# A change to a kernel

A Trainium2 kernel in raw Bass. Each change is traced through the code before it is run; then its result is given, and at the end why.

## The inputs

From the reference program:

~~~python
D_MODEL = 1024
BATCH = 1
SEQ = 1024
DEPTH = 2
CTX_LEN = 256
GRID_W = 64
HGRN_HEADS = 8
HGRN_HEAD_DIM = D_MODEL // HGRN_HEADS
CHUNK = 64
CONV_WIDTH = 3
FFN_HIDDEN = ((8 * D_MODEL + 3 * 256 - 1) // (3 * 256)) * 256
N_HGRN_LAYERS = (DEPTH + 1) // 2
N_CONV_LAYERS = DEPTH // 2
N_MOD = 6
EPS = 1e-6
F_FLOOR = 1e-6
kernel_name = "hybrid_hgrn2_shortconv_dit_trunk"
_drawn_inputs = setup_inputs
def setup_inputs(seed: int = 0) -> dict:
    key = jax.random.key(seed)
    ks = jax.random.split(key, 16)
    d = D_MODEL
    def nrm(k, shape, scale):
        return scale * jax.random.normal(k, shape, jnp.float32)
    return {
        "x": nrm(ks[0], (BATCH, SEQ, d), 1.0),
        "c": nrm(ks[1], (BATCH, d), 1.0),
        "ctx": nrm(ks[2], (BATCH, CTX_LEN, d), 1.0),
        "c_ctx": nrm(ks[3], (d,), 1.0),
        "ada_w": nrm(ks[4], (DEPTH, d, N_MOD * d), 0.5 * d ** -0.5),
        "ada_b": nrm(ks[5], (DEPTH, N_MOD * d), 0.01),
        "norm_w": 1.0 + nrm(ks[6], (DEPTH, 4, d), 0.05),
        "hgrn_w_in": nrm(ks[7], (N_HGRN_LAYERS, d, 5 * d), d ** -0.5),
        "hgrn_w_out": nrm(ks[8], (N_HGRN_LAYERS, d, d), d ** -0.5),
        "hgrn_gnorm": 1.0 + nrm(ks[9], (N_HGRN_LAYERS, HGRN_HEAD_DIM), 0.05),
        "hgrn_lb": 1.0 + nrm(ks[10], (N_HGRN_LAYERS, HGRN_HEADS * HGRN_HEAD_DIM), 0.5),
        "conv_w_in": nrm(ks[11], (N_CONV_LAYERS, d, 3 * d), d ** -0.5),
        "conv_w": nrm(ks[12], (N_CONV_LAYERS, CONV_WIDTH, d), CONV_WIDTH ** -0.5),
        "conv_w_out": nrm(ks[13], (N_CONV_LAYERS, d, d), d ** -0.5),
        "ffn_w_in": nrm(ks[14], (DEPTH, d, 2 * FFN_HIDDEN), d ** -0.5),
        "ffn_w_out": nrm(ks[15], (DEPTH, FFN_HIDDEN, d), FFN_HIDDEN ** -0.5),
    }
def setup_inputs(seed=0):
    import zlib
    import numpy as np
    out = dict(_drawn_inputs(seed))
    spreads = {}
    factors = {'ctx': 37.297, 'c_ctx': 26.881, 'hgrn_gnorm': 8.731}
    for name, (base, spread) in spreads.items():
        noise = np.random.default_rng([zlib.crc32(name.encode()), seed]).standard_normal(out[name].shape)
        drawn = base * np.exp(spread * noise) if base else spread * noise
        out[name] = __import__('jax').numpy.asarray(drawn.astype(out[name].dtype))
    for name, factor in factors.items():
        out[name] = (out[name] * factor).astype(out[name].dtype)
    return out
~~~

## The kernel

This version passes the check below. Parts that the changes do not touch are left out, as marked.

~~~python
from contextlib import ExitStack
import concourse.bass as bass
from concourse import mybir
F32 = mybir.dt.float32
F32R = mybir.dt.float32r
U8 = mybir.dt.uint8
ACT = mybir.ActivationFunctionType
ALU = mybir.AluOpType
P = 128
D = 1024
KB = D // P
SEQ, CTX = 1024, 256
HALF = 512
GRID_W = 64
HEADS = D // P
FFN = 2816
FFN_GROUPS = FFN // (2 * P)
LAT = SEQ // P
# ... lines 19 to 24 left out
FWD, BWD = 0, 1
# ... lines 26 to 29 left out
G_OUT = HEADS
G_CONV = G_OUT + 4
# ... lines 32 to 35 left out
N_HGRN_OUT = N_HEADS + HEADS * HEAD_PANELS
N_FFN0 = N_HGRN_OUT + KB
N_CONV = N_FFN0 + FFN_GROUPS * 6
N_CONV_OUT = N_CONV + KB * 3
N_FFN1 = N_CONV_OUT + KB
N_PANELS = N_FFN1 + FFN_GROUPS * 6
# ... lines 42 to 51 left out
NSQ = 2 * KB
BY_BLOCK = (0, 1, 5)
AFTER_FFN = (3, 7)
# ... lines 55 to 58 left out
def scan_readers(use):
# ... lines 60 to 69 left out
    if use < U_O:
        return [("state_b", STATE_OPS, STATE_AT[use - U_KVB] - 1)]
    if use < U_BC:
        return [("o_gated", 2, use - U_O)]
# ... lines 74 to 79 stand in the diff
    return t[i] if isinstance(i, int) else t[bass.ds(i, 1)].rearrange("o p n -> (o p) n")
def state_chunks(d):
    if d == FWD:
        return list(range(CHUNKS - 1))
    return list(range(CCH - 1, -1, -1)) + list(range(CHUNKS - 1, CCH, -1))
def build_trunk(nc, x, ctx, cond, ada, ada_bias, norm_w, lb_raw, gnorm, conv_w,
                w_hgrn_in, w_hgrn_out, w_conv_in, w_conv_out, w_ffn_in, w_ffn_out, out):
    base = (nc.sbuf_base + 31) // 32 * 32
    def at(name, kib, shape, dt=F32):
        return nc.alloc_sbuf_tensor_at(name, shape, dt, offset=base + int(kib * 1024))
    h_hi = at("h_hi", 0, [P, KB, SEQ], F32R)
    h_lo = at("h_lo", 32, [P, KB, SEQ], F32R)
    ada_first = at("ada_first", 0, [P, ADA_START, D])
    start_acc = at("start_acc", 184, [P, 2, ADA_START // ADA_GROUP, HALF])
    mix = at("mix", 64, [P, KB, SEQ])
    y = at("y", 64, [P, KB, SEQ])
    w_raw = at("w_raw", 96, [P, 2, D])
    w_hi = at("w_hi", 104, [P, 2, D], F32R)
    w_lo = at("w_lo", 112, [P, 2, D], F32R)
    ada_raw = at("ada_raw", 120, [P, 2, D])
# ... lines 100 to 103 left out
    scaled = at("scaled", 184, [P, 4, HALF])
    modulated = at("modulated", 192, [P, 4, HALF])
    squares = at("squares", 204, [P, 4, HALF])
# ... lines 107 to 138 left out
    def small(name, n):
        t = at(name, small_at[0], [P, n])
        small_at[0] += (4 * n + 31) // 32 * 32 / 1024
        return t
    ones = small("ones", 1)
    zero = small("zero", 1)
    cond_in = small("cond_in", 2 * KB)
    silu_cond = small("silu_cond", 2 * KB)
    bias = small("bias", 12 * KB)
    mods = small("mods", 12 * KB)
    cmods = small("cmods", 2 * KB)
    nw = small("nw", 8 * KB)
    lbr = small("lbr", KB)
    lb_exp = small("lb_exp", 3 * KB)
    lb = small("lb", KB)
    one_minus_lb = small("one_minus_lb", KB)
    gn = small("gn", 1)
    cw = small("cw", 3 * KB)
    in_scale = small("in_scale", 5 * KB)
    out_scale = small("out_scale", 4 * KB)
    var = small("var", KB)
    inv_var = small("inv_var", KB)
    rstd = small("rstd", KB)
# ... lines 162 to 167 stand in the diff
    ctx_mgr = ExitStack()
    with ctx_mgr:
        psum = ctx_mgr.enter_context(nc.psum_tensor("psum", [P, 8 * HALF], F32))
        names = """panel_loaded0 panel_loaded1 w_hi_done panel_split panel_started
            gemm_full gemm_evac ctx_full ctx_evac
# ... lines 173 to 179 stand in the diff
            gate_sig gs_ready o_squared o_gated o_sum_full ovar_done orstd_ready mix_ready mods_ready
            mix_hi mix_split
            hidden_done hidden_hi_done hidden_ready partial_full partial_evac y_zeroed
            conv_done""".split()
        S = {n: ctx_mgr.enter_context(nc.semaphore(n)) for n in names}
# ... lines 185 to 189 left out
        def bank(i, a=0, b=HALF):
            return psum[:, i * HALF + a:i * HALF + b]
# ... lines 192 to 194 left out
        sum_out = [bank(0 if norm in AFTER_FFN else 6, 0, KB) for norm in range(8)]
# ... lines 196 to 199 left out
        def chunk(t, c):
            return t[:, c * P:(c + 1) * P]
        def cols_of(half):
            return slice(half * HALF, (half + 1) * HALF)
# ... lines 204 to 207 left out
        def both(t, first, b):
            one = t[:, 0, first:first + P]
            width = t.shape[2]
            pattern = [list(one.ap[0]), [2 * b, P // (2 * b)], [width + b, 2], [1, b]]
            return bass.AP(tensor=one.tensor, offset=one.offset, ap=pattern)
        Q_HALF, K_HALF = (1, 0), (0, 1)
        def total_of(d, i):
            n = ALL >> i
# ... lines 216 to 221 stand in the diff
            def small_load(dst, src):
                sp.dma_start(dst, src).then_inc(S["small_loaded"], 16)
            def panel(n, slot, src):
                if not (isinstance(n, int) and n < 2):
                    sp.wait_ge(S["panel_split"], n - 1)
                sp.dma_start(w_raw[:, slot, :], src).then_inc(S[f"panel_loaded{slot}"], 16)
            def ada_panel(m, slot):
                if not (isinstance(m, int) and m < 2):
                    sp.wait_ge(S["ada_step"], m * 2 - 2)
                sp.dma_start(ada_raw[:, slot, :], pick(ada, m + ADA_START)).then_inc(S[f"ada_loaded{slot}"], 16)
# ... lines 232 to 287 left out
            with sp.Fori(0, KB // 2) as i:
                for e in range(2):
                    blk = i * 2 + e
                    for j in range(3):
                        panel(blk * 3 + (N_CONV + j), (e + j) % 2, pick(w_conv_in, blk * 3 + j))
                        for a in CONV_ADA[j]:
                            ada_panel(blk * ADA_GROUP + (ADA_GROUP * G_CONV + a), a % 2)
            stream(N_CONV_OUT, KB, w_conv_out)
            ffn_loads(N_FFN1, w_ffn_in[1], w_ffn_out[1])
            for half in range(2):
                for m in range(KB):
                    sp.wait_ge(S["x_updated"], updated(3, m, half))
# ... lines 300 to 302 left out
        def _(pool):
            pool.memset(ones[:, :], 1.0).then_inc(S["consts"], 1)
            pool.memset(zero[:, :], 0.0).then_inc(S["consts"], 1)
# ... lines 306 to 310 left out
            for n, (i, d) in enumerate((i, d) for i in range(LEVELS) for d in (FWD, BWD)):
# ... lines 312 to 314 left out
                                   pattern=[[-2 * b, P // (2 * b)], [0, b]], channel_multiplier=1
                                   ).then_inc(S["masks_f32"], 1)
                pool.wait_ge(S["masks_f32"], 2 * n + 1)
                pool.affine_select(out=m, in_=m, compare_op=ALU.is_ge, fill=0.0,
# ... lines 319 to 333 stand in the diff
                a, b = kb * P, (kb + 1) * P
                pe.matmul(out_ap, w_hi[:, slot, a:b], rhs_hi, start=first, stop=False)
                pe.matmul(out_ap, w_hi[:, slot, a:b], rhs_lo, start=False, stop=False)
                return pe.matmul(out_ap, w_lo[:, slot, a:b], rhs_hi, start=False, stop=last)
            def panel_begin(n):
                pe.wait_ge(S["panel_split"], n + 1)
            def gemm_blocks(n, o, slot, pair, operand_wait=None):
                for half in range(2):
                    dst = bank(2 * pair + half)
                    cols = slice(half * HALF, (half + 1) * HALF)
# ... lines 344 to 346 left out
                    for kb in range(KB):
                        if operand_wait is not None:
                            operand_wait(half, kb)
                        if half == 0 and kb == 0:
                            pe.matmul(dst, w_hi[:, slot, 0:P], h_hi[:, 0, cols], start=True,
                                      stop=False).then_inc(S["panel_started"], 1)
                            pe.matmul(dst, w_hi[:, slot, 0:P], h_lo[:, 0, cols], start=False, stop=False)
                            mm = pe.matmul(dst, w_lo[:, slot, 0:P], h_hi[:, 0, cols], start=False, stop=False)
                        else:
                            mm = products(dst, slot, kb, h_hi[:, kb, cols], h_lo[:, kb, cols],
# ... lines 357 to 360 left out
            def gemm_panel(n, o, slot, pair, operand_wait=None):
                for _ in gemm_blocks(n, o, slot, pair, operand_wait):
                    pass
            def pair_by_halves(n, o, operand_wait):
                for half in range(2):
                    for slot in range(2):
                        dst = bank(2 * half + slot)
                        if half == 0:
                            panel_begin(n + slot)
                        pe.wait_ge(S["gemm_evac"], o + 2 * half + slot + 1)
                        for kb in range(KB):
                            operand_wait(half, slot, kb)
                            rhs_hi, rhs_lo = h_hi[:, kb, cols_of(half)], h_lo[:, kb, cols_of(half)]
                            if kb == 0 and slot == half:
                                pe.matmul(dst, w_hi[:, slot, 0:P], rhs_hi, start=True,
                                          stop=False).then_inc(S["panel_started"], 1)
                                pe.matmul(dst, w_hi[:, slot, 0:P], rhs_lo, start=False, stop=False)
                                mm = pe.matmul(dst, w_lo[:, slot, 0:P], rhs_hi, start=False, stop=False)
# ... lines 379 to 395 stand in the diff
                for c in range(4 * half, 4 * half + 4):
                    mm = pe.matmul(bank(b, (c % 4) * P, (c % 4 + 1) * P), rstd[:, c:c + 1].broadcast_to([P, P]), ident[:, :],
                                   start=True, stop=True)
                mm.then_inc(S["bc_full"], 1)
            def ada_sums(g):
# ... lines 401 to 403 left out
                for j in range(ADA_GROUP):
                    mm = pe.matmul(ada_out[:, j:j + 1], ada_acc[:, j * P:(j + 1) * P], ones[:, :],
                                   start=True, stop=True)
                mm.then_inc(S["ada_summed"], 1)
            pe.sem_inc(S["scan_full"], SCAN_USES)
            pe.sem_inc(S["panel_started"], 1)
# ... lines 410 to 416 stand in the diff
                    for c in range(CCH):
                        mm = pe.matmul(csum_out[:, c:c + 1],
                                       chunk(squares[:, 2 * part + j // 2, :], (j % 2) * CCH + c), ones[:, :],
                                       start=(part == 0 and j == 0 and c == 0), stop=(part == 1 and j == 3),
                                       skip_group_check=True)
# ... lines 422 to 425 left out
            for c in range(CCH):
                mm = pe.matmul(bank(7, c * P, (c + 1) * P), crstd[:, c:c + 1].broadcast_to([P, P]),
                               ident[:, :], start=True, stop=True)
            mm.then_inc(S["cbc_full"], 1)
            for g in range(ADA_START // ADA_GROUP):
                for cond_of in range(2):
                    pe.wait_ge(S["start_step"], 16 * g + 15 + cond_of)
                    for j in range(ADA_GROUP):
                        c = 2 * (ADA_GROUP * g + j) + cond_of
                        mm = pe.matmul(ada_first_out[:, c:c + 1], start_acc[:, cond_of, g, j * P:(j + 1) * P],
                                       ones[:, :], start=True, stop=True)
            mm.then_inc(S["ada_first_done"], 1)
            pe.wait_ge(S["cscaled"], 1)
            def scan_use(hh, use):
                earlier = [u for u in range(use) if u % 2 == use % 2]
                if earlier:
                    for name, per_head, idx in scan_readers(earlier[-1]):
                        pe.wait_ge(S[name], hh * per_head + (credit[name] + idx + 1))
                else:
                    before = [u for u in range(SCAN_USES) if u % 2 == use % 2][-1]
                    for name, per_head, idx in scan_readers(before):
                        pe.wait_ge(S[name], hh * per_head + (credit[name] - per_head + idx + 1))
# ... lines 448 to 508 left out
            def head(gemm_of, parity, scan_of, first=False):
# ... lines 510 to 516 left out
                def steps():
# ... lines 518 to 520 left out
                    for i in range(HEAD_PANELS):
                        wait = (lambda half, kb: pe.wait_ge(S["h_ready"], KB * half + kb + 1)) if first and i == 0 else None
# ... lines 523 to 570 left out
            head(0, 0, None, first=True)
            with pe.Fori(0, HEADS // 2 - 1) as i:
                head(i * 2 + 1, 1, i * 2)
                head(i * 2 + 2, 0, i * 2 + 1)
            head(HEADS - 1, 1, HEADS - 2)
            head(None, 0, HEADS - 1)
# ... lines 577 to 624 stand in the diff
                        broadcast_rstd(norm, 1)
                return wait
            def ffn(f, n0, o0, wait, norm):
                def hidden_panels(n, o, first=0):
                    for j in range(first, FFN_HIDDEN_PANELS):
                        gemm_panel(n + j, o + 2 * j, j % 2, j % 2)
                def out_panels(n, grp, buf):
                    pe.wait_ge(S["hidden_ready"], grp * 4 + (4 * FFN_GROUPS * f + 4))
                    for j in range(FFN_OUT_PANELS):
                        panel_begin(n + j)
                        for m in range(4):
                            for half in range(2):
                                idx = j * 8 + m * 2 + half
                                cols = slice(half * HALF, (half + 1) * HALF)
                                dst = bank(4 + idx % 4)
                                pe.wait_ge(S["partial_evac"], grp * 16 + (16 * FFN_GROUPS * f + idx + 1))
                                for kb in range(2):
                                    a = (kb * 4 + m) * P
                                    mm = pe.matmul(dst, w_hi[:, j, a:a + P], hidden_hi[buf][:, kb, cols],
                                                   start=(kb == 0), stop=False)
                                    if m == 0 and half == 0 and kb == 0:
                                        mm.then_inc(S["panel_started"], 1)
                                    pe.matmul(dst, w_hi[:, j, a:a + P], hidden_lo[buf][:, kb, cols],
                                              start=False, stop=False)
                                    mm = pe.matmul(dst, w_lo[:, j, a:a + P], hidden_hi[buf][:, kb, cols],
                                                   start=False, stop=(kb == 1))
                                mm.then_inc(S["partial_full"], 1)
                def last_out_panels(n, grp, buf):
                    base_f = 16 * FFN_GROUPS * f + 16 * grp
                    pe.wait_ge(S["hidden_ready"], grp * 4 + (4 * FFN_GROUPS * f + 4))
                    for half in range(2):
                        cols = cols_of(half)
                        for j in range(FFN_OUT_PANELS):
                            if half == 0:
                                panel_begin(n + j)
                            for m in range(4):
                                idx = half * 8 + j * 4 + m
                                dst = bank(4 + idx % 4)
                                pe.wait_ge(S["partial_evac"], base_f + idx + 1)
                                for kb in range(2):
                                    a = (kb * 4 + m) * P
                                    mm = pe.matmul(dst, w_hi[:, j, a:a + P], hidden_hi[buf][:, kb, cols],
                                                   start=(kb == 0), stop=False)
                                    if m == 0 and half == j and kb == 0:
                                        mm.then_inc(S["panel_started"], 1)
                                    pe.matmul(dst, w_hi[:, j, a:a + P], hidden_lo[buf][:, kb, cols],
                                              start=False, stop=False)
# ... lines 672 to 683 stand in the diff
                with pe.Fori(0, (FFN_GROUPS - 1) // 2) as i:
                    for e in range(2):
                        hidden_panels(i * 12 + (n0 + 4 + 6 * e), i * 16 + (o0 + 8 + 8 * e))
                        out_panels(i * 12 + (n0 + 8 + 6 * e), i * 2 + e, e)
                last_out_panels(n0 + 6 * FFN_GROUPS - 2, FFN_GROUPS - 1, 0)
            out_projection(N_HGRN_OUT, O_HGRN_OUT, 1, 0, G_OUT)
            next_norm(2)
            ffn(0, N_FFN0, O_FFN0, start_wait(2, NSQ), 3)
            next_norm(4)
            def conv_block(blk, e, first=0):
                for j in range(first, 3):
                    gemm_panel(blk * 3 + (N_CONV + j), blk * 6 + (O_CONV + 2 * j), (e + j) % 2, (e + j) % 2)
                ada_sums(blk + G_CONV)
            pair_by_halves(N_CONV, O_CONV, start_wait(4, 2 * NSQ))
            conv_block(0, 0, 2)
            conv_block(1, 1)
            with pe.Fori(1, KB // 2) as i:
                conv_block(i * 2, 0)
                conv_block(i * 2 + 1, 1)
            out_projection(N_CONV_OUT, O_CONV_OUT, 5, NSQ)
            next_norm(6)
            ffn(1, N_FFN1, O_FFN1, start_wait(6, 3 * NSQ), 7)
        @block.scalar
        def _(act):
# ... lines 708 to 711 left out
            def square_step(norm, j, t):
                m, half = place(norm, j)
                if NSQ * norm + j >= 4:
                    act.wait_ge(S["squares_used"], NSQ * norm + j - 3)
                copy(squares[:, j % 4, :], t[:, m, cols_of(half)], "squares_ready", ACT.Square)
            def root(norm, half):
                c = slice(4 * half, 4 * half + 4)
                act.wait_ge(S["var_done"], 4 * norm + 2 * half + 2)
# ... lines 720 to 725 left out
            act.sem_inc(S["gemm_evac"], 4)
            act.sem_inc(S["ctx_evac"], 1)
            for name in ("scan_evac", "o_squared"):
                act.sem_inc(S[name], credit[name])
# ... lines 730 to 739 left out
            for part in range(2):
                act.wait_ge(S["squares_used"], NSQ - 2 + 2 * part)
# ... lines 742 to 747 left out
            def residual_square(norm, sub, j):
                m, half = place(norm, j)
                act.wait_ge(S["x_updated"], updated(sub, m, half))
# ... lines 751 to 756 left out
            def modulate(norm, inst, scale, shift):
                for half in range(2):
                    for m in range(KB):
                        n = NSQ * inst + KB * half + m
                        act.wait_ge(S["scaled_done"], n + 1)
# ... lines 762 to 881 left out
            act.wait_ge(S["scaled_done"], NSQ)
# ... lines 883 to 912 left out
            def ffn(f, o0, norm):
# ... lines 914 to 921 left out
                act.wait_ge(S["h_ready"], NSQ * (2 + 2 * f))
# ... lines 923 to 960 left out
            split_mix(NSQ, lambda m, half: act.wait_ge(S["conv_done"], 5 + 5 * m + 5), O_CONV_OUT)
# ... lines 962 to 967 left out
        def _(dve):
            V = nc.vector
            def tt(dst, a, b, op, sem):
                V.tensor_tensor(dst, a, b, op).then_inc(S[sem], 1)
            for name in ("scores_evac", "state_f", "state_b", "o_gated", "mix_ready"):
                dve.sem_inc(S[name], credit[name])
            dve.sem_inc(S["hidden_done"], 2)
            dve.sem_inc(S["partial_evac"], 4)
            dve.sem_inc(S["conv_done"], 5)
# ... lines 977 to 981 left out
            tt(e, lbr[:, :], one_layer, ALU.subtract, "params")
            dve.wait_ge(S["masks_f32"], 4 * LEVELS)
            V.tensor_copy(masks[:, :, :], mask_f32[:, :, :]).then_inc(S["gates_done"], 1)
            dve.wait_ge(S["params"], 3)
            V.reciprocal(inv, e).then_inc(S["params"], 1)
# ... lines 987 to 989 left out
            tt(lb[:, :], e, e, ALU.subtract, "params")
            dve.wait_ge(S["params"], 6)
            V.tensor_scalar(one_minus_lb[:, :], lb[:, :], -1.0, 1.0, ALU.mult, ALU.add).then_inc(S["params"], 1)
            dve.wait_ge(S["params"], 7)
# ... lines 994 to 1001 stand in the diff
                V.reciprocal(inv_var[:, c], var[:, c]).then_inc(S["var_done"], 1)
            def make_h(norm, inst):
                def low(half, m):
                    dve.wait_ge(S["h_hi_done"], NSQ * inst + KB * half + m + 1)
                    tt(h_lo[:, m, cols_of(half)], modulated[:, m % 4, :], h_hi[:, m, cols_of(half)],
                       ALU.subtract, "h_ready")
                for half in range(2):
                    dve.wait_ge(S["bc_full"], 2 * norm + half + 1)
                    for m in range(KB):
                        n = NSQ * inst + KB * half + m
                        if n >= 4:
                            dve.wait_ge(S["modulated_done"], n - 3)
                        tt(scaled[:, m % 4, :], xt[:, m, cols_of(half)], bank(bc(norm, half)), ALU.mult, "scaled_done")
                        if m >= 2:
                            low(half, m - 2)
                    low(half, KB - 2)
                    low(half, KB - 1)
                    if norm > 0 and half == 0:
# ... lines 1020 to 1025 stand in the diff
                    for m in range(KB + 1):
                        if m < KB:
                            tt(y[:, m, cols], y[:, m, cols], bank(bc(norm, half)), ALU.mult, "x_updated")
                        if m == 0:
                            continue
                        r = m - 1
                        dve.wait_ge(S["x_updated"], n0 + (2 * r + 1 if r == 0 else 2 * r))
                        V.scalar_tensor_tensor(xt[:, r, cols], y[:, r, cols],
                                               out_scale[:, sub * KB + r:sub * KB + r + 1],
                                               xt[:, r, cols], ALU.mult, ALU.add).then_inc(S["x_updated"], 1)
# ... lines 1036 to 1040 left out
            for g_first in range(ADA_START // ADA_GROUP):
                dve.wait_ge(S[f"ada_first{g_first}"], 16)
                for kb in range(KB):
                    src = ada_first[:, ADA_GROUP * g_first + kb // 2, (kb % 2) * HALF:(kb % 2 + 1) * HALF]
                    for cond_of in range(2):
                        acc = start_acc[:, cond_of, g_first, :]
                        weight = silu_cond[:, 2 * kb + cond_of:2 * kb + cond_of + 1]
                        if kb == 0:
                            V.tensor_scalar(acc, src, weight, None, ALU.mult).then_inc(S["start_step"], 1)
                        else:
                            dve.wait_ge(S["start_step"], 16 * g_first + 2 * kb + cond_of - 1)
                            V.scalar_tensor_tensor(acc, src, weight, acc, ALU.mult, ALU.add
# ... lines 1053 to 1057 left out
            V.tensor_scalar(cvar[:, 0:CCH], csum_out, 1.0 / D, EPS, ALU.mult, ALU.add).then_inc(S["cvar_done"], 1)
            dve.wait_ge(S["cvar_done"], 1)
            V.reciprocal(cvar[:, CCH:2 * CCH], cvar[:, 0:CCH]).then_inc(S["cvar_done"], 1)
# ... lines 1061 to 1068 left out
            def weigh(dst, scale, weights, sem):
                V.scalar_tensor_tensor(dst, scale, 1.0, weights, ALU.add, ALU.mult).then_inc(S[sem], 1)
# ... lines 1071 to 1075 left out
            def ada_rows(g, a):
                dve.wait_ge(S[f"ada_loaded{a % 2}"], g * 32 + 16 * (a // 2 + 1))
                for t in range(2):
# ... lines 1079 to 1081 left out
                    if kb == 0:
                        dve.wait_ge(S["ada_summed"], g + 1)
                        V.tensor_scalar(ada_acc[:, :], src, weight, None, ALU.mult).then_inc(S["ada_step"], 1)
                    else:
                        dve.wait_ge(S["ada_step"], g * 8 + kb)
                        V.scalar_tensor_tensor(ada_acc[:, :], src, weight, ada_acc[:, :],
                                               ALU.mult, ALU.add).then_inc(S["ada_step"], 1)
# ... lines 1089 to 1092 left out
            def head(gemm_of, scan_of):
# ... lines 1094 to 1097 left out
                def q_and_totals(d):
                    V.tensor_tensor(qd[d][:, :], q[:, :], lat(gates[d]), ALU.mult).then_inc(scan_sem[d], 1)
                def decay_level(i):
                    b = 1 << i
                    tot = [total_of(d, i).rearrange("p (n two) -> p n two", two=2) for d in (FWD, BWD)]
                    for part in range(2):
# ... lines 1104 to 1106 left out
                        for d in (FWD, BWD):
                            if part == 0:
                                dve.wait_ge(scan_sem[d], hs * SCAN_STEPS + (1 + 5 * i))
                            n0, n1 = k0 // (2 * b), k1 // (2 * b)
                            kk = halves(k[d][:, k0:k1], b)[:, :, K_HALF[d], :]
                            V.tensor_tensor(kk, kk, tot[d][:, n0:n1, 1 - K_HALF[d]:2 - K_HALF[d]].broadcast_to(
                                [P, n1 - n0, b]), ALU.mult).then_inc(scan_sem[d], 1)
                            if d == BWD:
                                dve.wait_ge(S["scores_evac"], hs * SCORE_EVACS + (SCORE_EVACS + 2 * i + part + 1))
                            n0, n1 = (CTX + q0) // (2 * b), (CTX + q1) // (2 * b)
                            qq = halves(qd[d][:, q0:q1], b)[:, :, Q_HALF[d], :]
                            V.tensor_tensor(qq, qq, tot[d][:, n0:n1, 1 - Q_HALF[d]:2 - Q_HALF[d]].broadcast_to(
                                [P, n1 - n0, b]), ALU.mult).then_inc(scan_sem[d], 1)
# ... lines 1120 to 1126 left out
                def states(d, part):
                    order = state_chunks(d)
                    for j in range(4 * part, min(4 * part + 4, CHUNKS - 1)):
# ... lines 1130 to 1132 left out
                        step = -1 if d == BWD else 1
                        first = 0 if d == FWD else LAT - 1
                        def place(s):
                            return state[d][:, first + step * (1 if s == 1 else s - 2), :]
                        if j == 0:
                            dve.wait_ge(scan_sem[d], hs * SCAN_STEPS + SCAN_STEPS)
                            V.tensor_copy(place(1), src).then_inc(state_sem[d], 1)
                        else:
                            dve.wait_ge(state_sem[d], hs * STATE_OPS + (STATE_OPS + j))
                            c = order[j]
                            V.scalar_tensor_tensor(place(j + 1), place(j), total_of(d, LEVELS)[:, c:c + 1], src,
                                                   ALU.mult, ALU.add).then_inc(state_sem[d], 1)
                if hs is not None:
                    lbs, oml = lb[:, bass.ds(hs, 1)], one_minus_lb[:, bass.ds(hs, 1)]
                    base_g = hs * 6 + 1
                    for d in (FWD, BWD):
# ... lines 1149 to 1152 left out
                        V.tensor_scalar(k[d][:, :], k[d][:, :], oml, None, ALU.mult).then_inc(S["gates_done"], 1)
# ... lines 1154 to 1188 left out
                    V.reciprocal(ovar[:, LAT:2 * LAT], ovar[:, 0:LAT]).then_inc(S["ovar_done"], 1)
# ... lines 1190 to 1210 left out
            def split_mix(inst):
                for half in range(2):
                    for m in range(KB):
                        dve.wait_ge(S["mix_hi"], NSQ * inst + KB * half + m + 1)
                        tt(h_lo[:, m, cols_of(half)], mix[:, m, cols_of(half)], h_hi[:, m, cols_of(half)],
                           ALU.subtract, "mix_split")
            def ffn(f):
                V.memset(y[:, :, :], 0.0).then_inc(S["y_zeroed"], 1)
# ... lines 1219 to 1230 left out
                def add_last_partials(norm):
                    g0 = 16 * FFN_GROUPS * f + 16 * (FFN_GROUPS - 1)
                    dve.wait_ge(S["partial_evac"], g0 + 4)
                    for idx in range(NSQ):
                        m, half = idx % KB, idx // KB
                        dve.wait_ge(S["partial_full"], g0 + idx + 1)
                        tt(y[:, m, cols_of(half)], y[:, m, cols_of(half)], bank(4 + idx % 4), ALU.add,
                           "partial_evac")
                        if idx == KB + 3:
                            variance(norm, 0)
                def add_partials(grp):
                    g0 = 16 * FFN_GROUPS * f
                    dve.wait_ge(S["partial_evac"], grp * 16 + (g0 + 4))
                    for m in range(KB):
                        for half in range(2):
                            idx = 2 * m + half
                            dst = y[:, m, half * HALF:(half + 1) * HALF]
                            dve.wait_ge(S["partial_full"], grp * 16 + (g0 + idx + 1))
                            tt(dst, dst, bank(4 + idx % 4), ALU.add, "partial_evac")
                def hidden_group(grp, o, buf, first=False):
                    for kb in range(2):
                        hidden_block(grp * 2 + kb, o + 4 * kb, buf, kb, first and kb == 0)
                o0 = (O_FFN0, O_FFN1)[f]
                hidden_group(0, o0, 0, first=True)
                dve.wait_ge(S["y_zeroed"], f + 1)
                with dve.Fori(0, (FFN_GROUPS - 1) // 2) as i:
                    for e in range(2):
                        hidden_group(i * 2 + (e + 1), i * 16 + (o0 + 8 + 8 * e), 1 - e)
                        add_partials(i * 2 + e)
                add_last_partials(AFTER_FFN[f])
            split_mix(0)
# ... lines 1262 to 1268 stand in the diff
            dve.wait_ge(S["x_reloaded"], 16)
            dve.wait_ge(S["mods_ready"], 4)
            add_residual(1, 0)
            make_h(2, 1)
# ... lines 1273 to 1275 left out
            def conv_block(blk):
# ... lines 1277 to 1282 left out
                for a in range(ADA_GROUP):
                    ada_rows(blk + G_CONV, a)
# ... lines 1285 to 1288 left out
                V.tensor_scalar(conv_v[:, :], conv_u[:, :], tap(1), None, ALU.mult).then_inc(S["conv_done"], 1)
                dve.wait_ge(S["conv_done"], c0 + 2)
                V.scalar_tensor_tensor(v[:, :, 1:], u[:, :, :GRID_W - 1], tap(0), v[:, :, 1:],
                                       ALU.mult, ALU.add).then_inc(S["conv_done"], 1)
                dve.wait_ge(S["conv_done"], c0 + 3)
                V.scalar_tensor_tensor(v[:, :, :GRID_W - 1], u[:, :, 1:], tap(2), v[:, :, :GRID_W - 1],
                                       ALU.mult, ALU.add).then_inc(S["conv_done"], 1)
# ... lines 1296 to 1298 left out
                ada_bias_add(blk + G_CONV)
            with dve.Fori(0, KB) as i:
                conv_block(i)
            dve.wait_ge(S["ada_evac"], G_CONV + KB)
            tt(out_scale[:, 2 * KB:3 * KB], mods[:, 8 * KB:9 * KB], nw[:, 5 * KB:6 * KB], ALU.mult, "mods_ready")
# ... lines 1304 to 1309 stand in the diff
            make_h(6, 3)
            ffn(1)
            add_residual(7, 3)
def kernel(x, c, ctx, c_ctx, ada_w, ada_b, norm_w, hgrn_w_in, hgrn_w_out, hgrn_gnorm, hgrn_lb,
# ... lines 1314 to 1319 left out
        kb, m = w.shape[0] // P, w.shape[1] // parts // P
# ... lines 1321 to 1327 left out
    arrays["ada"] = np.concatenate([w.reshape(ADA_GROUP, 2, P, -1, HALF).transpose(3, 0, 2, 1, 4).reshape(-1, P, D)
# ... lines 1329 to 1334 left out
    arrays["w_hgrn_in"] = panels(a(hgrn_w_in)[0], 5)[:, list(HEAD_PARTS)].reshape(-1, P, D)
# ... lines 1336 to 1349 left out
~~~

## The check

Each version is built for the chip and then run in the instruction-level simulator with its race detector on. The run must end, and the outputs must be finite and agree with the reference within bounds. A version can fail by a data race, a semaphore race, a deadlock, NaN or inf, wrong values, a read of memory that it has not written, or a refusal by the build. The simulator fills memory that was never written with NaN and refuses most reads of bytes that still belong to an earlier tile.

## Change 1, to the kernel above

~~~diff
--- before.py
+++ after.py
@@ -74,6 +74,8 @@
     return [("mix_ready", 2, use - U_BC)]
 def updated(sub, m, half):
     return 2 * KB * (2 * sub + half) + min(2 * m + 3, 2 * KB)
+def added(norm, half):
+    return NSQ * norm + (NSQ - 1 + half if norm in BY_BLOCK else KB * (half + 1))
 def place(norm, j):
     return (j // 2, j % 2) if norm in BY_BLOCK else (j % KB, j // KB)
 def pick(t, i):
@@ -162,6 +164,7 @@
     cvar = small("cvar", 2 * CCH)
     crstd = small("crstd", CCH)
     ada_acc = small("ada_acc", HALF)
+    square_acc = [at("square_acc0", 212, [P, HALF]), small("square_acc1", HALF)]
     ovar = small("ovar", 2 * LAT)
     orstd = small("orstd", LAT)
     assert base + (small_at[0]) * 1024 <= nc.sbuf_usable_end
@@ -173,7 +176,7 @@
             ada_first0 ada_first1 ada_first2 ada_first3 start_step ada_loaded0 ada_loaded1 ada_step ada_first_done ada_summed ada_evac
             small_loaded x_loaded ctx_loaded x_reloaded stored
             masks_f32 consts silu_done cmod_done params
-            squares_ready squares_used var_done rstd_ready bc_full scaled_done x_updated
+            squares_ready squares_used summed var_done rstd_ready bc_full scaled_done x_updated
             modulated_done h_hi_done h_ready
             csq_ready csq_used cvar_done crstd_ready cbc_full cscaled cmodulated chi_done hc_ready
             sigmoids gates_done diag_ready scan_f scan_b k_merged scan_full scan_evac scores_evac state_f state_b
@@ -216,6 +219,18 @@
             if i == 0:
                 return gates[d][:, :]
             return (totals[d] if i % 2 else totals_even[d])[:, 0:n]
+        def add_squares(ops, engine, norm, j):
+            m, half = place(norm, j)
+            acc = square_acc[half][:, :]
+            n = NSQ * norm + j
+            if m == 0:
+                engine.wait_ge(S["squares_ready"], n + 1)
+                ops.tensor_tensor(acc, squares[:, j % 4, :], zero[:, 0:1].broadcast_to([P, HALF]), ALU.add
+                                  ).then_inc(S["squares_used"], 1)
+            else:
+                engine.wait_ge(S["squares_ready"], n + 1)
+                engine.wait_ge(S["squares_used"], n)
+                ops.tensor_tensor(acc, acc, squares[:, j % 4, :], ALU.add).then_inc(S["squares_used"], 1)
         block = ctx_mgr.enter_context(nc.Block())
         @block.sync
         def _(sp):
@@ -319,15 +334,33 @@
                                    base=b * K_HALF[d] + b - 1,
                                    pattern=[[2 * b, P // (2 * b)], [0, b]], channel_multiplier=-1
                                    ).then_inc(S["masks_f32"], 1)
-            with pool.Fori(0, N_PANELS // 2) as i:
-                for slot in range(2):
-                    pool.wait_ge(S[f"panel_loaded{slot}"], i * 16 + 16)
-                    pool.wait_ge(S["panel_started"], i * 2 + slot + 1)
-                    pool.tensor_tensor(w_hi[:, slot, :], w_raw[:, slot, :],
-                                       zero[:, 0:1].broadcast_to([P, D]), ALU.add).then_inc(S["w_hi_done"], 1)
-                    pool.wait_ge(S["w_hi_done"], i * 2 + slot + 1)
-                    pool.tensor_tensor(w_lo[:, slot, :], w_raw[:, slot, :], w_hi[:, slot, :],
-                                       ALU.subtract).then_inc(S["panel_split"], 1)
+            def split(n, slot):
+                pool.wait_ge(S[f"panel_loaded{slot}"], (n - slot) * 8 + 16)
+                pool.wait_ge(S["panel_started"], n + 1)
+                pool.tensor_tensor(w_hi[:, slot, :], w_raw[:, slot, :],
+                                   zero[:, 0:1].broadcast_to([P, D]), ALU.add).then_inc(S["w_hi_done"], 1)
+                pool.wait_ge(S["w_hi_done"], n + 1)
+                pool.tensor_tensor(w_lo[:, slot, :], w_raw[:, slot, :], w_hi[:, slot, :],
+                                   ALU.subtract).then_inc(S["panel_split"], 1)
+            def splits(n0, n1):
+                with pool.Fori(n0 // 2, n1 // 2) as i:
+                    for slot in range(2):
+                        split(i * 2 + slot, slot)
+            def norms_before(n, norms):
+                split(n, 0)
+                for norm in norms:
+                    for j in range(NSQ):
+                        add_squares(pool, pool, norm, j)
+                split(n + 1, 1)
+            splits(0, N_FFN0)
+            norms_before(N_FFN0, (2,))
+            splits(N_FFN0 + 2, N_CONV)
+            norms_before(N_CONV, (3, 4))
+            splits(N_CONV + 2, N_FFN1)
+            norms_before(N_FFN1, (6,))
+            splits(N_FFN1 + 2, N_PANELS)
+            for j in range(NSQ):
+                add_squares(pool, pool, 7, j)
         @block.tensor
         def _(pe):
             def products(out_ap, slot, kb, rhs_hi, rhs_lo, first, last):
@@ -379,17 +412,22 @@
                             else:
                                 mm = products(dst, slot, kb, rhs_hi, rhs_lo, kb == 0, kb == KB - 1)
                         mm.then_inc(S["gemm_full"], 1)
-            def square_sums(norm, j):
-                m, half = place(norm, j)
-                if j == (NSQ - 1 if norm in BY_BLOCK[1:] else KB) and norm > 0:
+            def start_sums(j):
+                m, half = place(0, j)
+                pe.wait_ge(S["squares_ready"], j + 1)
+                for c in range(4):
+                    mm = pe.matmul(sum_out[0][:, 4 * half + c:4 * half + c + 1],
+                                   chunk(squares[:, j % 4, :], c), ones[:, :],
+                                   start=(j == 0 and c == 0), stop=(m == KB - 1), skip_group_check=True)
+                mm.then_inc(S["squares_used"], 1)
+            def norm_sums(norm, half):
+                pe.wait_ge(S["squares_used"], added(norm, half))
+                if half == 1:
                     pe.wait_ge(S["var_done"], 4 * norm + 1)
-                pe.wait_ge(S["squares_ready"], NSQ * norm + j + 1)
-                first = j == 0 or (j == KB and norm not in BY_BLOCK)
                 for c in range(4):
                     mm = pe.matmul(sum_out[norm][:, 4 * half + c:4 * half + c + 1],
-                                   chunk(squares[:, j % 4, :], c), ones[:, :],
-                                   start=(first and c == 0), stop=(m == KB - 1), skip_group_check=True)
-                mm.then_inc(S["squares_used"], 1)
+                                   chunk(square_acc[half], c), ones[:, :], start=True, stop=True)
+                mm.then_inc(S["summed"], 1)
             def broadcast_rstd(norm, half):
                 pe.wait_ge(S["rstd_ready"], 2 * norm + half + 1)
                 b = bc(norm, half)
@@ -410,7 +448,8 @@
             pe.sem_inc(S["ada_summed"], 1)
             pe.wait_ge(S["consts"], 5)
             for j in range(NSQ):
-                square_sums(0, j)
+                start_sums(j)
+            pe.sem_inc(S["summed"], 2)
             for part in range(2):
                 pe.wait_ge(S["csq_ready"], part + 1)
                 for j in range(4):
@@ -577,48 +616,31 @@
             def out_projection(n0, o0, norm, split_before, group=None):
                 pair_by_halves(n0, o0, lambda half, slot, kb: pe.wait_ge(
                     S["mix_split"], split_before + KB * half + kb + 1))
-                square_sums(norm, 0)
-                square_sums(norm, 1)
                 if group is not None:
                     ada_sums(group)
                 with pe.Fori(1, KB // 2 - 1) as i:
                     gemm_panel(i * 2 + n0, i * 4 + o0, 0, 0)
-                    sums_in_loop(norm, i * 4 - 2, 2)
                     gemm_panel(i * 2 + (n0 + 1), i * 4 + (o0 + 2), 1, 1)
-                    sums_in_loop(norm, i * 4, 0)
                     if group is not None:
                         ada_sums(i + group)
                 n, o = n0 + KB - 2, o0 + 2 * KB - 4
                 gemm_panel(n, o, 0, 0)
-                square_sums(norm, NSQ - 6)
-                square_sums(norm, NSQ - 5)
                 if group is not None:
                     ada_sums(group + 3)
                 for step, _ in enumerate(gemm_blocks(n + 1, o + 2, 1, 1)):
-                    if step in (3, 4):
-                        square_sums(norm, NSQ - 7 + step)
                     if step == KB + 3:
-                        square_sums(norm, NSQ - 2)
+                        norm_sums(norm, 0)
                     if step == KB + 6:
                         broadcast_rstd(norm, 0)
-                square_sums(norm, NSQ - 1)
+                norm_sums(norm, 1)
                 broadcast_rstd(norm, 1)
-            def sums_in_loop(norm, j, slot):
-                for half in range(2):
-                    pe.wait_ge(S["squares_ready"], j + (NSQ * norm + half + 1))
-                    for c in range(4):
-                        mm = pe.matmul(sum_out[norm][:, 4 * half + c:4 * half + c + 1],
-                                       chunk(squares[:, slot + half, :], c), ones[:, :],
-                                       start=False, stop=False, skip_group_check=True)
-                    mm.then_inc(S["squares_used"], 1)
             def next_norm(norm):
-                for j in range(KB):
-                    square_sums(norm, j)
+                norm_sums(norm, 0)
                 broadcast_rstd(norm, 0)
             def start_wait(norm, before):
                 def wait(half, slot, kb):
-                    if half == 0 and slot == 0:
-                        square_sums(norm, KB + kb)
+                    if half == 0 and slot == 0 and kb == 4:
+                        norm_sums(norm, 1)
                     if slot == 0:
                         pe.wait_ge(S["h_ready"], before + KB * half + kb + 1)
                     if half == 0 and slot == 1 and kb == 3:
@@ -672,12 +694,10 @@
                                     mm = pe.matmul(dst, w_lo[:, j, a:a + P], hidden_hi[buf][:, kb, cols],
                                                    start=False, stop=(kb == 1))
                                 mm.then_inc(S["partial_full"], 1)
-                                if half == 1 and j == 0:
-                                    square_sums(norm, 2 * m)
-                                    square_sums(norm, 2 * m + 1)
+                                if idx == KB + 3:
+                                    norm_sums(norm, 0)
                     broadcast_rstd(norm, 0)
-                    for j in range(KB, NSQ):
-                        square_sums(norm, j)
+                    norm_sums(norm, 1)
                     broadcast_rstd(norm, 1)
                 pair_by_halves(n0, o0, wait)
                 hidden_panels(n0, o0, 2)
@@ -994,8 +1014,7 @@
             dve.wait_ge(S["gates_done"], 1)
             def variance(norm, half):
                 c = slice(4 * half, 4 * half + 4)
-                last = NSQ - 1 + half if norm in BY_BLOCK else KB * (half + 1)
-                dve.wait_ge(S["squares_used"], NSQ * norm + (last if norm > 0 else NSQ))
+                dve.wait_ge(S["summed"], 2 * norm + (half + 1 if norm > 0 else 2))
                 V.tensor_scalar(var[:, c], sum_out[norm][:, c], 1.0 / D, EPS, ALU.mult, ALU.add
                                 ).then_inc(S["var_done"], 1)
                 dve.wait_ge(S["var_done"], 4 * norm + 2 * half + 1)
@@ -1020,6 +1039,8 @@
                         variance(norm, 1)
             def add_residual(norm, sub):
                 for half in range(2):
+                    if norm in BY_BLOCK and half == 0:
+                        add_squares(V, dve, norm, NSQ - 1)
                     dve.wait_ge(S["bc_full"], 2 * norm + half + 1)
                     n0 = 2 * KB * (2 * sub + half)
                     cols = cols_of(half)
@@ -1262,7 +1283,12 @@
             for group in range(G_OUT, G_CONV):
                 for a in range(ADA_GROUP):
                     ada_rows(group, a)
+                if group < G_CONV - 1:
+                    for j in range(4 * (group - G_OUT), 4 * (group - G_OUT) + 4):
+                        add_squares(V, dve, 1, j)
                 ada_bias_add(group)
+            for j in range(NSQ - 4, NSQ - 1):
+                add_squares(V, dve, 1, j)
             dve.wait_ge(S["ada_evac"], G_CONV)
             weigh(in_scale[:, 2 * KB:3 * KB], mods[:, 7 * KB:8 * KB], nw[:, 4 * KB:5 * KB], "mods_ready")
             variance(1, 0)
@@ -1304,6 +1330,8 @@
             weigh(in_scale[:, 3 * KB:4 * KB], mods[:, 10 * KB:11 * KB], nw[:, 6 * KB:7 * KB], "mods_ready")
             tt(out_scale[:, 3 * KB:4 * KB], mods[:, 11 * KB:12 * KB], nw[:, 7 * KB:8 * KB], ALU.mult, "mods_ready")
             split_mix(1)
+            for j in range(NSQ - 1):
+                add_squares(V, dve, 5, j)
             variance(5, 0)
             dve.wait_ge(S["mods_ready"], 7)
             add_residual(5, 2)
~~~

### Trace

1. The diff, hunk by hunk.
   - `added(norm, half)`: new target counts on `squares_used`.
   - `square_acc`: two [128, 512] fp32 buffers, one at 212 KiB and one in the small region.
   - Semaphore `summed` is added.
   - `add_squares(ops, engine, norm, j)`: adds `squares[:, j % 4, :]` into `square_acc[half]` and increments `squares_used`.
   - Pool: the one panel loop becomes `splits` and `norms_before`, with norms 2, 3, 4, 6 between panel splits and norm 7 after the last one.
   - PE: `square_sums` becomes `start_sums` (norm 0) and `norm_sums` (four matmuls per half into `sum_out[norm]`); `pe.sem_inc(S["summed"], 2)` is added.
   - PE: `out_projection`, `next_norm`, `start_wait` and `last_out_panels` get the new call places.
   - DVE: `variance` waits on `summed`; norms 1 and 5 are accumulated on DVE, their last block in `add_residual`.

2. Operands and space. `squares` is 4 x 512 x 4 = 8192 bytes at 204 KiB, so it ends at 212 KiB, where `square_acc0` starts and runs to 214. What else lies there is in the left-out lines 107 to 138, and so is the start of the small region, so no total can be formed. The Pool adds read and write SBUF only, which the Trainium skill on PSUM permits for GpSimd. Each accumulator is first written by a copy (`squares + zero`) at m == 0, so no unwritten byte enters it. That closes.

3. Accumulation order. For norm 2, j = 0 waits `squares_ready` >= 33. Then j = 1 waits `squares_ready` >= 34 and `squares_used` >= 33, so the read of acc follows its write. At j = 8, m == 0 and the other accumulator starts; j = 9 waits 41. For norm 1, j = 0 and 1 start both halves and j = 2 waits 18, which covers both. The last, j = 15, waits 31. Targets: `added(1, 0)` = 16 + 15 = 31, where half 0's last block is j = 14; `added(1, 1)` = 32; `added(2, 0)` = 40; `added(2, 1)` = 48. All of them match.

4. Can a new norm overwrite an accumulator that PE still reads? Norm 4 half 0 needs `x_updated` from `add_residual(3, ...)`, which waits `bc_full` for norm 3 half 0, and that is issued after `norm_sums(3, 0)` and its variance. Half 1 has the same chain. Ordered.

5. `summed` for norm 0. `start_sums` puts `squares_used` on its matmuls, but `pe.sem_inc(S["summed"], 2)` is a separate instruction, and `variance(0, ...)` now waits only for `summed` >= 2. The Trainium skill on PSUM says that an increment on a sequencer instruction such as a nop is no completion signal for a matmul before it. Whether `sem_inc` is such an instruction is not printed, and where DVE calls `variance(0, ...)` and after which other waits is in left-out lines. The exposure is possible, not established. Later norms attach `summed` to the last matmul.

6. Do Pool's splits meet PE in an order that both can follow? The credits: `pe.sem_inc(S["panel_started"], 1)` once, then one increment per panel at its marked matmul. `split(n, slot)` waits `panel_started` >= n + 1, so it needs panels 0 to n - 1 started. `split(0)` needs 1, the credit alone; `split(1)` needs 2, panel 0's. The load count (n - slot) * 8 + 16 gives 16, 16, 32, 32 for n = 0 to 3, as in the old loop.

7. Norm 2. `norms_before(N_FFN0, (2,))` first runs `split(N_FFN0, 0)`, which needs the last panel of the out projection started. That increment comes at the first block of `gemm_blocks`, before `norm_sums(1, 0)` at step KB + 3 = 11, whose adds are on DVE. Pool then takes 16 adds and splits N_FFN0 + 1. PE issues `norm_sums(2, 0)` in `next_norm`, and `norm_sums(2, 1)` in `start_wait` at half 0, slot 0, kb 4, before slot 1 calls `panel_begin(n + 1)`. PE never needs panel N_FFN0 + 1 ahead of the adds. This one proceeds.

8. Norm 3, at the end of the first FFN. `splits(N_FFN0 + 2, N_CONV)` ends with `split(N_CONV - 1, 1)`, which needs `panel_started` >= N_CONV: panel N_CONV - 2 started. Next is `norms_before(N_CONV, (3, 4))`, whose first call is `split(N_CONV, 0)`, before any `add_squares(..., 3, j)`. It waits `panel_started` >= N_CONV + 1, so panel N_CONV - 1 has to have started.

9. Where does panel N_CONV - 1 start? N_CONV = N_FFN0 + 6 * FFN_GROUPS, and `last_out_panels(n0 + 6 * FFN_GROUPS - 2, ...)` handles N_CONV - 2 (j = 0) and N_CONV - 1 (j = 1). The increment is under `if m == 0 and half == j and kb == 0`. For j = 1 that is half 1, m 0, so idx = 1 * 8 + 1 * 4 + 0 = 12. The increment for j = 0 comes at idx 0.

10. What does PE do before idx 12? Idx 8 to 11 are half 1, j 0, m 0 to 3. After idx 11 the new line `if idx == KB + 3` is true (KB + 3 = 11) and PE runs `norm_sums(3, 0)`. Its first line waits `squares_used` >= `added(3, 0)` = 48 + 8 = 56. Norms 0 to 2 supply 48. Counts 49 to 56 come only from `add_squares(pool, pool, 3, j)`, j = 0 to 7.

11. Could another increment release either side? At that point `panel_started` is 1 + (N_CONV - 1) = N_CONV, one short. The missing increment stands behind the waiting `norm_sums` in PE's own program. For `squares_used`, DVE adds only norms 1 and 5, and norm 5 comes much later. ACT only waits on it. Pool's adds for norm 3 stand behind `split(N_CONV, 0)` in Pool's program. PE waits for Pool and Pool for PE: a closed cycle on every schedule. The old `square_sums` at half 1, j 0 waited only for ACT's `squares_ready`, so there was no such edge.

12. The other places. Norm 7: all splits end first; `split(N_PANELS - 1, 1)` needs only panel N_PANELS - 2, whose increment is at idx 0 of its `last_out_panels`, so the adds that `norm_sums(7, 0)` waits for would run before idx 11. Norm 6: `split(N_FFN1, 0)` needs the last conv-out panel started, before norm 6's sums. Norms 1 and 5 do not use Pool. Only norm 3 has the cycle. DVE's `variance(3, 0)` inside `add_last_partials` waits for `summed` from the same blocked `norm_sums`.

13. Ranking: the cycle between PE's `norm_sums(3, 0)` and Pool's `split(N_CONV, 0)` is certain from printed lines. The norm 0 `summed` increment comes earlier in the run but is only a possible race, since its ordering rests on left-out lines. The forecast is a run that stops at the end of the first FFN with PE waiting for `squares_used` 56 and Pool waiting for `panel_started` N_CONV + 1.

Verdict before the run: it deadlocks (chance of passing: 4 in 100).

### Result

The version failed with a data race.

~~~text
PsumBankConflict: PSUM bank conflict (core 0): DVE READ(psum) and the earlier PE WRITE(psum) both use PSUM bank 6, partitions 0-31, and nothing orders them: the earlier instruction is PE instruction #64 and engine DVE is only synchronized with PE instructions through #48.
Prior Instruction I-1418 :  PE Matmult out=[dt.float32@psum_set+3079:[[4096, 128], [1, 1]]] in=[dt.float32@ones_102_set:[[1, 128], [1, 1]], dt.float32@squares_65_set+1920:[[2048, 128], [1, 128]]] start_tensor_calc=False stop_tensor_calc=True tile_size=(128, 128) tile_position=(0, 0)  update:S[squares_used]++1
Current Instruction I-10069 : DVE TensorScalarPtr wait:S[summed]>=2 out=[dt.float32@var_118_set:[[8, 128], [1, 4]]] in=[dt.float32@psum_set+3072:[[4096, 128], [1, 4]], 0.0009765625, 0.000001] op0=AluOpType.mult reverse0=False op1=AluOpType.add reverse1=False apply_transpose=False is_tensor_scalar_addr=False is_scalar_tensor_tensor=False is_tensor_tensor_scan=False negate_second_output=False  update:S[var_done]++1
  Fil
~~~

## Trying a fix

Step 5 found the reported race: `pe.sem_inc(S["summed"], 2)` satisfies DVE's wait while PE #64, the column 3079 matmul, is unordered; DVE knows PE only through #48. `variance(0, ...)` must wait for 16 matmul-attached increments. Steps 8 to 11's cycle also needs norm 3's adds before `split(N_CONV, 0)`.

~~~diff
--- before.py
+++ after.py
@@ -356,5 +356,7 @@
             norms_before(N_FFN0, (2,))
             splits(N_FFN0 + 2, N_CONV)
-            norms_before(N_CONV, (3, 4))
+            for j in range(NSQ):
+                add_squares(pool, pool, 3, j)
+            norms_before(N_CONV, (4,))
             splits(N_CONV + 2, N_FFN1)
             norms_before(N_FFN1, (6,))
@@ -450,5 +452,4 @@
             for j in range(NSQ):
                 start_sums(j)
-            pe.sem_inc(S["summed"], 2)
             for part in range(2):
                 pe.wait_ge(S["csq_ready"], part + 1)
@@ -1015,5 +1016,8 @@
             def variance(norm, half):
                 c = slice(4 * half, 4 * half + 4)
-                dve.wait_ge(S["summed"], 2 * norm + (half + 1 if norm > 0 else 2))
+                if norm > 0:
+                    dve.wait_ge(S["summed"], 2 * norm + half - 1)
+                else:
+                    dve.wait_ge(S["squares_used"], NSQ)
                 V.tensor_scalar(var[:, c], sum_out[norm][:, c], 1.0 / D, EPS, ALU.mult, ALU.add
                                 ).then_inc(S["var_done"], 1)
~~~

Norm 0 again waits for the completion of all 16 `start_sums`. Without the credit, `summed` runs from 1 at norm 1 half 0 to 14 at norm 7 half 1. Pool's first eight norm 3 adds need nothing from idx 12 on, so PE gets 56, starts panel N_CONV - 1, and the later adds and split follow. The space at 212 KiB and left-out waits on ACT and DVE remain the risk, since the first fault stopped the run early. Chance of passing: 82 in 100.

The patched version passed the check.

The run confirms that the patched version passes, though it was not run on a chip. The patch cures the reported race: norm 0 again waits for its 16 matmul blocks, and `summed` serves only the norms that use accumulators. The hunk that moves norm 3's adds ahead of `split(N_CONV, 0)` was not tested alone. It gives up splitting panel N_CONV before those adds.

## Why change 1 failed

The deciding rule is in the Trainium skill on PSUM: semaphore operations run on the sequencer, which waits for earlier matmuls to be dispatched, not completed. Before the change `variance(0, ...)` was protected by `squares_used` >= NSQ, which the matmuls of `square_sums` raised themselves.

On a chip a PE write and a DVE read of one bank and quadrant can collide, and the skill reports error 1004 and wrong data. So a chip could be harmed too (not run).

The trace in hindsight. Step 5 had the right lines but left them open: "Whether `sem_inc` is such an instruction is not printed". The same page names semaphore operations as sequencer-only, which settles it. The diff also shows the removed wait, which for norm 0 was `squares_used` >= NSQ. Step 13 then demoted the race as resting on left-out lines, though the only printed raise of `summed` for norm 0 is that `sem_inc`. It also ranked it below a deadlock that comes later in the run, at the end of the first FFN, while `variance(0, ...)` comes in the first norm. So its forecast of how the run would stop, and the verdict of a deadlock, were wrong: the check stopped at the race.

The deadlock of steps 8 to 11 holds up on recount. No run showed it, since the race stopped the first run, and the patched version does not have it: norm 3's adds stand before `norms_before(N_CONV, (4,))`.

To carry over. When a wait is moved from a semaphore that matmuls raise to one raised by a standalone `sem_inc` on PE, check whether any completion still orders the PSUM write before the read. Rank two faults by which the run reaches first.
